# A change to a kernel

A Trainium2 kernel in raw Bass for eight cores. Each change is traced through the code before it is run; then its result is given, and at the end why.

## The inputs

From the reference program:

~~~python
D_MODEL = 2048
BATCH = 1
SEQ = 16384
DEPTH = 2
DEC_BATCH = 8
DEC_SEQ = 32
PAST_LEN = 1024
N_MIXERS = 2
N_CONV_LAYERS = (DEPTH + 1) // 2
N_POOL_LAYERS = DEPTH // 2
CONV_WIDTH = 3
CONV_HIST = CONV_WIDTH - 1
POOL_WINDOWS = (2, 4, 8, 16)
POOL_GROUPS = len(POOL_WINDOWS)
POOL_GC = D_MODEL // POOL_GROUPS
POOL_HIST = max(POOL_WINDOWS) - 1
D_FF = 4 * D_MODEL
EPS = 1e-6
def setup_inputs(seed: int = 0) -> dict:
    key = jax.random.key(seed)
    ks = jax.random.split(key, 16)
    f32 = jnp.float32
    D = D_MODEL
    return {
        "x_prompt": jax.random.normal(ks[0], (BATCH, SEQ, D), f32),
        "x_sample": jax.random.normal(ks[1], (DEC_BATCH, DEC_SEQ, D), f32),
        "cache_conv": jax.random.normal(ks[2], (N_CONV_LAYERS, DEC_BATCH, CONV_HIST, D), f32),
        "cache_pool": jax.random.normal(ks[3], (N_POOL_LAYERS, DEC_BATCH, POOL_HIST, D), f32),
        "mix_norm": 1.0 + 0.02 * jax.random.normal(ks[4], (DEPTH, D), f32),
        "ffn_norm": 1.0 + 0.02 * jax.random.normal(ks[5], (DEPTH, D), f32),
        "conv_w_in": jax.random.normal(ks[6], (N_CONV_LAYERS, D, 3 * D), f32) * D ** -0.5,
        "conv_w": jax.random.normal(ks[7], (N_CONV_LAYERS, CONV_WIDTH, D), f32) * CONV_WIDTH ** -0.5,
        "conv_w_out": jax.random.normal(ks[8], (N_CONV_LAYERS, D, D), f32) * D ** -0.5,
        "pool_w": jax.random.normal(ks[9], (N_POOL_LAYERS, POOL_GROUPS, POOL_GC, POOL_GC), f32) * POOL_GC ** -0.5,
        "pool_scale": 1.0 + 0.02 * jax.random.normal(ks[10], (N_POOL_LAYERS, D), f32),
        "ffn_w1": jax.random.normal(ks[11], (DEPTH, D, D_FF), f32) * D ** -0.5,
        "ffn_w2": jax.random.normal(ks[12], (DEPTH, D_FF, D), f32) * D_FF ** -0.5,
        "final_norm": 1.0 + 0.02 * jax.random.normal(ks[13], (D,), f32),
    }
~~~

## The kernel

This version passes the check below.

~~~python
import numpy as np
from contextlib import ExitStack
import concourse.bass as bass
import concourse.mybir as mybir
from concourse.bass_utils import run_bass_kernel_spmd
F32 = mybir.dt.float32
BF16 = mybir.dt.bfloat16
AF = mybir.ActivationFunctionType
ALU = mybir.AluOpType
D, DFF, NPC, NS = 2048, 8192, 2048, 32
NCORES = 8
KC, HG, NG, PGC = D // 128, 8, DFF // 1024, D // 512
CONV_HIST, POOL_HIST = 2, 15
HALO = CONV_HIST + POOL_HIST
EPS = 1e-6
WINDOWS = (2, 4, 8, 16)
P, T, W = 3, 700, 350
NB, NMAIN, NSQ, NRT, NQ, NXS = 8, 6, 8, 3, 3, 6
ZLAG = 4
NSLAB = 160
G_MIX0, G_MIX1, G_FFN0, G_FFN1, G_FIN, PSCALE, TAP = 0, 1, 2, 3, 4, 5, 6
NVEC = 9
GAIN = (G_MIX0, G_FFN0, G_MIX1, G_FFN1, G_FIN)
LASTP = HALO + NPC - 2 * T
SEGS = [[(0, T)], [(0, T)], [(0, LASTP), (LASTP, T - LASTP)]]
SAMP0 = LASTP
UW = T + 4
QH = 16 + POOL_HIST
QW = 2 * QH + W
SW = QW
NSTATE = 2 * HALO
def pieces(p, s):
    c0, c1 = s * W, (s + 1) * W
    return [(max(c0, a), min(c1, a + n) - max(c0, a), k)
            for k, (a, n) in enumerate(SEGS[p]) if a < c1 and c0 < a + n]
def make_items():
    out, due = [], []
    count = 0
    def put(item):
        out.append(item)
    def tile(item):
        nonlocal count
        put(item)
        count += 1
        while due and due[0][0] <= count:
            put(due.pop(0)[1])
    def later(lag, *new):
        for item in new:
            due.append((count + lag, item))
        due.sort(key=lambda d: d[0])
    def flush(i, s):
        for d in [d for d in due if d[1][0] in ("ss", "rc") and d[1][2:4] == (i, s)]:
            due.remove(d)
            put(d[1])
    def summed(p, i, s, m, lag):
        later(lag, ("ss", p, i, s, m))
        if m == KC - 1:
            later(lag + 2, ("rc", p, i, s))
    for s in range(2):
        for m in range(KC):
            put(("z0", 0, m, s))
            put(("ss", 0, 0, s, m))
        put(("rc", 0, 0, s))
    for p in range(P):
        n = 0
        for mp in range(KC // 2):
            for kind in (1, 2, 0):
                for s in range(2):
                    for j in range(2):
                        tile(("in", p, mp, kind, s, j))
                        n += 1
                        if p > 0 and n == 4:
                            flush(4, 1)
                        if p > 0 and 4 < n <= 4 + KC:
                            put(("fin", p - 1, n - 5, 1))
        for blk in range(2):
            for s in range(2):
                for m in range(8 * blk, 8 * blk + 8):
                    tile(("wo", p, m, s))
                    summed(p, 1, s, m, 3)
        for l in range(2):
            i = 2 * l + 1
            if l == 1:
                flush(3, 0)
            else:
                flush(1, 0)
            for n in range(2 * HG):
                tile(("h", p, l, n // HG, n % HG, 0))
                if l == 1 and n == 1:
                    flush(2, 1)
                for k in range(KC):
                    if l == 1 and n == 1 + 15 * k // KC:
                        tile(("pw", p, k, 1))
                        if k >= ZLAG:
                            summed(p, 3, 1, k - ZLAG, 3)
            if l == 1:
                put(("pwend", p, 1))
                for m in range(KC - ZLAG, KC):
                    summed(p, 3, 1, m, 3)
            flush(i, 1)
            for n in range(2 * HG):
                tile(("h", p, l, n // HG, n % HG, 1))
            for g in range(2, NG):
                for m in range(KC):
                    for s in range(2):
                        tile(("f", p, l, g - 2, m, s))
                for q in range(4):
                    for s in range(2):
                        for j in range(2):
                            tile(("h", p, l, g, 2 * q + j, s))
            norm = 2 if l == 0 else 4
            pools = {7 + 5 * k // 4: k for k in range(KC)} if l == 0 else {}
            for s in range(2):
                for n in range(2 * KC):
                    g, m = NG - 2 + n // KC, n % KC
                    tile(("f", p, l, g, m, s))
                    if g == NG - 1:
                        summed(p, norm, s, m, 6 if norm == 4 and s == 0 else 3)
                    if s == 0 and l == 1 and p < P - 1 and n < KC:
                        for b in range(2):
                            put(("z0", p + 1, n, b))
                            summed(p + 1, 0, b, n, 3)
                    if s == 1 and n in pools:
                        k = pools[n]
                        tile(("pw", p, k, 0))
                        if p == P - 1:
                            tile(("ph", p, k, 0))
                        if k >= ZLAG:
                            summed(p, 3, 0, k - ZLAG, 3)
                    if s == 1 and l == 1 and n >= 8 and n % 3 != 2:
                        k = (n - 8) - (n - 8 + 2) // 3
                        if k < KC:
                            put(("fin", p, k, 0))
                    if s == 1 and l == 0 and n == 28:
                        put(("pwend", p, 0))
                        for m in range(KC - ZLAG, KC):
                            summed(p, 3, 0, m, 3)
    flush(4, 1)
    for m in range(KC):
        put(("fin", P - 1, m, 1))
    return out
def slab_of(item):
    k = item[0]
    if k == "in":
        _, p, mp, kind, s, j = item
        return p * NSLAB + 3 * mp + (1, 2, 0).index(kind), j
    if k == "wo":
        _, p, m, s = item
        return p * NSLAB + 24 + m // 2, m % 2
    if k in ("h", "f"):
        _, p, l, g, a, s = item
        at = (8 * g - 4 if g > 1 else 4 * g) if k == "h" else (8 * g + 8 if g < NG - 2 else 4 * g + 32)
        n = p * NSLAB + 32 + 64 * l + at
        return (n + a // 2, a % 2) if k == "h" else (n + a // 4, a % 4)
    return None
ITEMS = make_items()
SLAB_LAST = {slab_of(it)[0]: it for it in ITEMS if slab_of(it)}
class Engine:
    def __init__(self, e):
        self.e, self.seen = e, {}
    def wait_ge(self, sem, value):
        if self.e is not None and self.seen.get(sem.name, 0) < value:
            self.seen[sem.name] = value
            self.e.wait_ge(sem, value)
class Skip:
    def __getattr__(self, name):
        return lambda *a, **k: self
def build_program():
    nc = bass.Bass("TRN2", target_bir_lowering=False)
    def dram(name, shape, kind="ExternalInput"):
        return nc.dram_tensor(name, shape, F32, kind=kind).ap()
    xin = dram("xin", [P, 128, KC, T])
    cvec = dram("cvec", [128, NVEC * KC])
    posv_d = dram("posv", [128, POOL_HIST])
    hist_d = dram("hist", [128, KC, HALO])
    w_all = dram("w_all", [NSLAB, 128, 4096])
    w_pool = dram("w_pool", [4, 128, 2048])
    y_out = dram("y_out", [P, 128, KC, T], kind="ExternalOutput")
    state_out = dram("state_out", [128, KC, NSTATE], kind="ExternalOutput")
    with ExitStack() as es:
        def sb(name, shape, dt):
            return es.enter_context(nc.sbuf_tensor(name, shape, dt))
        def semaphore(name):
            return es.enter_context(nc.semaphore(name))
        x = sb("x", [128, KC, T], F32)
        z = sb("z", [128, KC, T], BF16)
        scr = sb("scr", [128, 2 * HG, T], BF16)
        slabs = [sb(f"slab{i}", [128, 4096], BF16) for i in range(NB)]
        pslab = [sb(f"pslab{i}", [128, PGC, 512], BF16) for i in range(2)]
        mix = sb("mix", [128, 6 * UW], F32)
        cs, ub, cv = ([mix[:, (2 * a + j) * UW:(2 * a + j + 1) * UW] for j in range(2)] for a in range(3))
        xs = [mix[:, i * UW:i * UW + T] for i in range(NXS)]
        qb = [mix[:, i * QW:(i + 1) * QW] for i in range(NQ)]
        sm = [mix[:, NQ * QW + i * SW:NQ * QW + (i + 1) * SW] for i in range(2)]
        r0, r0sq, r = sb("r0", [128, T], F32), sb("r0sq", [128, T], F32), sb("r", [128, T], F32)
        rs = [sb(f"rs{s}", [128, W], F32) for s in range(2)]
        sq = [sb(f"sq{i}", [128, W], BF16) for i in range(NSQ)]
        rt = [sb(f"rt{i}", [128, W], F32) for i in range(NRT)]
        cvs = sb("cvs", [128, NVEC * KC], F32)
        ones = sb("ones", [128, 128], BF16)
        posv = sb("posv_sb", [128, POOL_HIST], F32)
        tab = sb("tab", [128, 4, POOL_HIST], F32)
        hist = sb("hist_sb", [128, KC, HALO], F32)
        zhb = sb("zhb", [128, KC, POOL_HIST], BF16)
        ut = sb("ut", [128, KC, CONV_HIST], F32)
        qt = sb("qt", [128, KC, POOL_HIST], F32)
        qh = sb("qh", [128, KC, POOL_HIST], F32)
        st = sb("st", [128, KC, NSTATE], F32)
        ps = es.enter_context(nc.psum_tensor("ps", [128, 8, 512], F32))
        mm_done = semaphore("mm_done")
        act_done = semaphore("act_done")
        dve_done = semaphore("dve_done")
        pool_done = semaphore("pool_done")
        const_in = semaphore("const_in")
        slab_full = [semaphore(f"slab_full{i}") for i in range(NB)]
        pslab_full = [semaphore(f"pslab_full{i}") for i in range(2)]
        x_in = [semaphore(f"x_in{i}") for i in range(8)]
        xs_in = [semaphore(f"xs_in{i}") for i in range(NXS)]
        y_sent = [semaphore(f"y_sent{s}") for s in range(2)]
        state_sent = semaphore("state_sent")
        at = {}
        bank = {}
        slot = {}
        def gv(i, m):
            return cvs[:, i * KC + m:i * KC + m + 1]
        def cols(s):
            return slice(s * W, (s + 1) * W)
        def source(p, m):
            return x[:, m, :] if p == 0 else xs[m % NXS]
        def source_in(p, m, s):
            if p == 0:
                return x_in[4 * s + m // 4], 16
            i = m % NXS
            return xs_in[i], 16 * ((p - 1) * -(-(KC - i) // NXS) + m // NXS + 1)
        def pslab_no(p, m, s):
            return 8 * p + 4 * s + m // PGC
        def q_pieces(p, s):
            got, o = [], 0
            for c, n, k in pieces(p, s):
                got.append((c, n, k, o + QH))
                o += QH + n
            return got
        def tensor(eng, e):
            done = n = 0
            users = {}
            def tick(inst, *names):
                nonlocal done
                inst.then_inc(mm_done, 1)
                done += 1
                for name in names:
                    at[name] = (mm_done, done)
            def tile(item):
                nonlocal n
                b = n % NMAIN
                if b in users:
                    eng.wait_ge(*at.get(("out",) + users[b], (dve_done, 0)))
                users[b], bank[item] = item, b
                n += 1
                return b
            def dense(item, view, j, rhs, nk, s):
                b = tile(item)
                for k in range(nk):
                    inst = e.matmul(ps[:, b, :W], view[:, k, j * 128:(j + 1) * 128], rhs[:, k, cols(s)],
                                    start=k == 0, stop=k == nk - 1)
                tick(inst, ("mm",) + item)
            eng.wait_ge(*at.get(("consts",), (dve_done, 0)))
            for it in ITEMS:
                kind, p = it[0], it[1]
                if kind in ("in", "wo", "h", "f"):
                    sl, j = slab_of(it)
                    s = it[4] if kind == "in" else it[-1]
                    eng.wait_ge(slab_full[sl % NB], 16 * (sl // NB + 1))
                if kind == "in":
                    eng.wait_ge(*at.get(("z0", p, KC - 1, s), (dve_done, 0)))
                    dense(it, slabs[sl % NB][:, :].rearrange("p (k n) -> p k n", k=KC), j, z, KC, s)
                elif kind == "wo":
                    eng.wait_ge(*at.get(("y", p, KC - 1, s), (dve_done, 0)))
                    dense(it, slabs[sl % NB][:, :].rearrange("p (k n) -> p k n", k=KC), j, scr, KC, s)
                elif kind == "h":
                    eng.wait_ge(*at.get(("z", p, 2 * it[2] + 1, KC - 1, s), (act_done, 0)))
                    dense(it, slabs[sl % NB][:, :].rearrange("p (k n) -> p k n", k=KC), j, z, KC, s)
                elif kind == "f":
                    l, g = it[2], it[3]
                    eng.wait_ge(*at.get(("h", p, l, g, HG - 1, s), (act_done, 0)))
                    dense(it, slabs[sl % NB][:, :].rearrange("p (k n) -> p k n", k=HG), j,
                          scr[:, (g % 2) * HG:(g % 2 + 1) * HG, :], HG, s)
                elif kind == "pw":
                    _, p, m, s = it
                    v, g = pslab_no(p, m, s), m // PGC
                    eng.wait_ge(pslab_full[v % 2], 16 * (v // 2 + 1))
                    eng.wait_ge(*at.get(("z", p, 2, 4 * g + 3, s), (act_done, 0)))
                    dense(it, pslab[v % 2], m % PGC, z[:, g * PGC:(g + 1) * PGC, :], PGC, s)
                elif kind == "ph":
                    _, p, m, s = it
                    v, g = pslab_no(p, m, s), m // PGC
                    b = tile(it)
                    for k in range(PGC):
                        inst = e.matmul(ps[:, b, :POOL_HIST], pslab[v % 2][:, k, (m % PGC) * 128:(m % PGC + 1) * 128],
                                        zhb[:, g * PGC + k, :], start=k == 0, stop=k == PGC - 1)
                    tick(inst, ("mm",) + it)
                elif kind == "ss":
                    _, p, i, s, m = it
                    if m == 0:
                        if ("ss", s) in users:
                            eng.wait_ge(*at.get(("rs",) + users["ss", s], (act_done, 0)))
                        users["ss", s] = (p, i, s)
                    eng.wait_ge(*at.get(("sq", p, i, m, s), (act_done, 0)))
                    tick(e.matmul(ps[:, 6 + s, :W], ones[:, :], sq[slot.get((p, i, m, s), 0)][:, :],
                                  start=m == 0, stop=m == KC - 1), ("ss", p, i, s, m))
        def scalar(eng, e):
            done = nsq = nq = 0
            squared = {}
            held = {}
            def tick(inst, *names):
                nonlocal done
                inst.then_inc(act_done, 1)
                done += 1
                for name in names:
                    at[name] = (act_done, done)
            def square(p, i, m, s, src):
                nonlocal nsq
                b = nsq % NSQ
                if b in squared:
                    eng.wait_ge(*at.get(("ss",) + squared[b], (mm_done, 0)))
                squared[b], slot[p, i, m, s] = (p, i, s, m), b
                nsq += 1
                tick(e.activation(out=sq[b][:, :], in_=src, func=AF.Square), ("sq", p, i, m, s))
            def next_norm(p, i, m, s):
                eng.wait_ge(*at.get(("x", p, i, m, s), (dve_done, 0)))
                if i < 4:
                    read = {1: ("in", p, KC // 2 - 1, 0, s, 1), 2: ("h", p, 0, NG - 1, HG - 1, s),
                            3: ("ph" if p == P - 1 and s == 0 else "pw", p, m // PGC * PGC + 3, s)}[i]
                    eng.wait_ge(*at.get(("mm",) + read, (mm_done, 0)))
                    tick(e.activation(out=z[:, m, cols(s)], in_=x[:, m, cols(s)], func=AF.Copy, scale=gv(GAIN[i], m)),
                         ("z", p, i, m, s))
                square(p, i, m, s, x[:, m, cols(s)])
            eng.wait_ge(const_in, 48)
            for it in ITEMS:
                kind, p = it[0], it[1]
                if kind == "z0":
                    _, p, m, s = it
                    eng.wait_ge(*source_in(p, m, s))
                    square(p, 0, m, s, source(p, m)[:, cols(s)])
                elif kind == "in" and it[3] == 2 and it[4] == 1:
                    _, p, mp, _, _, j = it
                    m, u = 2 * mp + j, ub[j]
                    eng.wait_ge(*at.get(("z0", p, KC - 1, 1), (dve_done, 0)))
                    eng.wait_ge(*at.get(("taps", p, mp - 1, j), (dve_done, 0)))
                    eng.wait_ge(*at.get(("consts",), (dve_done, 0)))
                    for k, (a, n) in enumerate(SEGS[p]):
                        tick(e.activation(out=u[:, a + 2 * k:a + 2 * k + 2], func=AF.Copy,
                                          in_=ut[:, m, :] if k == 0 else hist[:, m, 0:CONV_HIST]), ("u hist", p, m))
                    eng.wait_ge(*at.get(("u", p, mp, j, 1), (dve_done, 0)))
                    eng.wait_ge(*at.get(("y", p, m - 2, 1), (dve_done, 0)))
                    for k, (a, n) in enumerate(SEGS[p]):
                        o = a + 2 * (k + 1)
                        tick(e.activation(out=cv[j][:, a:a + n], in_=u[:, o:o + n], func=AF.Copy, scale=gv(TAP + 2, m)),
                             ("tap", p, mp, j))
                    end = SEGS[p][0][1]
                    eng.wait_ge(*at.get(("u hist", p, m), (act_done, 0)))
                    tick(e.activation(out=ut[:, m, :], in_=u[:, end:end + 2], func=AF.Copy), ("u read", p, mp, j))
                    if p == P - 1:
                        e.activation(out=st[:, m, 0:2], in_=u[:, end:end + 2], func=AF.Copy)
                        tick(e.activation(out=st[:, m, 2:4], in_=u[:, SAMP0 + NS + 2:SAMP0 + NS + 4], func=AF.Copy),
                             ("u read", p, mp, j))
                elif kind == "wo":
                    next_norm(p, 1, it[2], it[3])
                elif kind == "h":
                    _, p, l, g, hc, s = it
                    if g >= 2:
                        eng.wait_ge(*at.get(("mm", "f", p, l, g - 2, KC - 1, s), (mm_done, 0)))
                    elif l == 1:
                        eng.wait_ge(*at.get(("mm", "f", p, 0, NG - 2 + g, KC - 1, s), (mm_done, 0)))
                    else:
                        eng.wait_ge(*at.get(("mm", "wo", p, KC - 1, s), (mm_done, 0)))
                    eng.wait_ge(*at.get(("rt",) + it, (dve_done, 0)))
                    tick(e.activation(out=scr[:, (g % 2) * HG + hc, cols(s)], in_=rt[slot.get(it, 0)][:, :],
                                      func=AF.Square), it)
                elif kind == "f" and it[3] == NG - 1:
                    next_norm(p, 2 + 2 * it[2], it[4], it[5])
                elif kind == "pw":
                    _, p, m, s = it
                    b = slot.get(it, 0)
                    q = qb[b]
                    eng.wait_ge(*at.get(("y", p, KC - 1, 1), (dve_done, 0)))
                    if b in held and held[b][1] == p:
                        eng.wait_ge(*at.get(("x", p, 3) + held[b][2:], (dve_done, 0)))
                    held[b] = it
                    for c, n, k, o in q_pieces(p, s):
                        tick(e.activation(out=q[:, o - POOL_HIST:o], in_=qt[:, m, :] if k == 0 else qh[:, m, :],
                                          func=AF.Copy), ("q hist",) + it)
                    eng.wait_ge(*at.get(("q",) + it, (dve_done, 0)))
                    eng.wait_ge(*at.get(("q hist",) + it, (act_done, 0)))
                    c, n, k, o = q_pieces(p, s)[0]
                    tick(e.activation(out=qt[:, m, :], in_=q[:, o + n - POOL_HIST:o + n], func=AF.Copy),
                         ("q tail",) + it)
                    if m >= ZLAG:
                        next_norm(p, 3, m - ZLAG, s)
                elif kind == "pwend":
                    for m in range(KC - ZLAG, KC):
                        next_norm(p, 3, m, it[2])
                elif kind == "ph":
                    _, p, m, s = it
                    eng.wait_ge(*at.get(("mm",) + it, (mm_done, 0)))
                    tick(e.activation(out=qh[:, m, :], in_=ps[:, bank[it], :POOL_HIST], func=AF.Copy,
                                      scale=gv(PSCALE, m)), ("out",) + it)
                elif kind == "ss" and it[4] == KC - 1:
                    _, p, i, s, m = it
                    eng.wait_ge(*at.get(it, (mm_done, 0)))
                    if ("rs", s) in held:
                        eng.wait_ge(*at.get(("r",) + held["rs", s], (dve_done, 0)))
                    held["rs", s] = (p, i, s)
                    tick(e.activation(out=rs[s][:, :], in_=ps[:, 6 + s, :W], func=AF.Sqrt, scale=1.0 / D, bias=EPS),
                         ("rs", p, i, s))
        def vector(eng, e):
            done = nrt = nq = 0
            squared, pooled = {}, {}
            def tick(inst, *names):
                nonlocal done
                inst.then_inc(dve_done, 1)
                done += 1
                for name in names:
                    at[name] = (dve_done, done)
            def add_to_x(it, i, m, s):
                eng.wait_ge(*at.get(("mm",) + it, (mm_done, 0)))
                eng.wait_ge(dve_done, summed.get((m, s), 0))
                tick(e.tensor_tensor(out=x[:, m, cols(s)], in0=ps[:, bank[it], :W], in1=x[:, m, cols(s)], op=ALU.add),
                     ("x", it[1], i, m, s), ("out",) + it)
                summed[m, s] = done
            def taps(p, mp, j):
                m = 2 * mp + j
                eng.wait_ge(*at.get(("tap", p, mp, j), (act_done, 0)))
                for t in (1, 0):
                    for k, (a, n) in enumerate(SEGS[p]):
                        o = a + 2 * k + t
                        tick(e.scalar_tensor_tensor(out=cv[j][:, a:a + n], in0=ub[j][:, o:o + n], scalar=gv(TAP + t, m),
                                                    in1=cv[j][:, a:a + n], op0=ALU.mult, op1=ALU.add),
                             ("taps", p, mp, j))
                    eng.wait_ge(dve_done, done)
            def pool_end(p, m, s):
                b = pooled[m]
                eng.wait_ge(*at.get(("less", p, m, s), (pool_done, 0)))
                eng.wait_ge(dve_done, sums_done[m])
                for c, n, k, o in q_pieces(p, s):
                    tick(e.scalar_tensor_tensor(out=x[:, m, c:c + n], in0=sm[b][:, o:o + n], scalar=1.0 / WINDOWS[m // PGC],
                                                in1=x[:, m, c:c + n], op0=ALU.mult, op1=ALU.add), ("x", p, 3, m, s))
                summed[m, s] = done
            summed, sums_done = {}, {}
            tick(e.memset(ones[:, :], 1.0))
            tick(e.memset(ut[:, :, :], 0.0))
            tick(e.memset(qt[:, :, :], 0.0))
            eng.wait_ge(const_in, 48)
            tick(e.tensor_copy(out=zhb[:, :, :], in_=hist[:, :, CONV_HIST:]))
            for g, w in enumerate(WINDOWS):
                tick(e.tensor_scalar(out=tab[:, g, :], in0=posv[:, :], scalar1=float(w), scalar2=1.0 / w,
                                     op0=ALU.min, op1=ALU.mult))
            eng.wait_ge(dve_done, done)
            tick(e.reciprocal(out=tab[:, :, :], in_=tab[:, :, :]), ("consts",))
            for it in ITEMS:
                kind, p = it[0], it[1]
                if kind == "z0":
                    _, p, m, s = it
                    eng.wait_ge(*source_in(p, m, s))
                    eng.wait_ge(*at.get(("mm", "h", p - 1, 1, NG - 1, HG - 1, s), (mm_done, 0)))
                    tick(e.tensor_scalar(out=z[:, m, cols(s)], in0=source(p, m)[:, cols(s)], scalar1=gv(G_MIX0, m),
                                         scalar2=None, op0=ALU.mult), it)
                elif kind == "rc":
                    _, p, i, s = it
                    to = r0 if i == 0 else r
                    eng.wait_ge(*at.get(("rs", p, i, s), (act_done, 0)))
                    if i == 0:
                        eng.wait_ge(*at.get(("cvr", p - 1, KC // 2 - 1, 1), (pool_done, 0)))
                    tick(e.reciprocal(out=to[:, cols(s)], in_=rs[s][:, :]), ("r", p, i, s))
                    eng.wait_ge(dve_done, done)
                    if i == 0:
                        tick(e.tensor_tensor(out=r0sq[:, cols(s)], in0=r0[:, cols(s)], in1=r0[:, cols(s)], op=ALU.mult))
                        eng.wait_ge(dve_done, done)
                elif kind == "in":
                    _, p, mp, kd, s, j = it
                    b, m = bank.get(it, 0), 2 * mp + j
                    if kd == 0 and s == 0 and j == 0:
                        taps(p, mp, 1)
                    eng.wait_ge(*at.get(("mm",) + it, (mm_done, 0)))
                    if kd == 1:
                        eng.wait_ge(*at.get(("sq", p, 0, KC - 1, 1), (act_done, 0)))
                        tick(e.tensor_tensor(out=cs[j][:, cols(s)], in0=ps[:, b, :W], in1=r0sq[:, cols(s)], op=ALU.mult),
                             ("out",) + it, ("c", p, mp, s, j))
                    elif kd == 2:
                        eng.wait_ge(*at.get(("c", p, mp, s, j), (dve_done, 0)))
                        eng.wait_ge(*at.get(("u read", p, mp - 1, j), (act_done, 0)))
                        for c, n, k in pieces(p, s):
                            o = c + 2 * (k + 1)
                            tick(e.tensor_tensor(out=ub[j][:, o:o + n], in0=cs[j][:, c:c + n],
                                                 in1=ps[:, b, c - s * W:c - s * W + n], op=ALU.mult),
                                 ("out",) + it, ("u", p, mp, j, s))
                        if s == 1 and j == 1:
                            taps(p, mp, 0)
                    else:
                        eng.wait_ge(*at.get(("cvr", p, mp, j), (pool_done, 0)))
                        eng.wait_ge(*at.get(("mm", "f", p - 1, 1, NG - 1, KC - 1, 1), (mm_done, 0)))
                        tick(e.tensor_tensor(out=scr[:, m, cols(s)], in0=ps[:, b, :W], in1=cv[j][:, cols(s)], op=ALU.mult),
                             ("out",) + it, ("y", p, m, s))
                elif kind == "wo":
                    _, p, m, s = it
                    eng.wait_ge(x_in[4 * s + m // 4], 16 * (p + 1))
                    add_to_x(it, 1, m, s)
                elif kind == "h":
                    _, p, l, g, hc, s = it
                    b = nrt % NRT
                    eng.wait_ge(*at.get(("mm",) + it, (mm_done, 0)))
                    if b in squared:
                        eng.wait_ge(*at.get(squared[b], (act_done, 0)))
                    squared[b], slot[it] = it, b
                    nrt += 1
                    eng.wait_ge(*at.get(("r", p, 2 * l + 1, s), (dve_done, 0)))
                    tick(e.scalar_tensor_tensor(out=rt[b][:, :], in0=ps[:, bank.get(it, 0), :W], scalar=0.0, in1=r[:, cols(s)],
                                                op0=ALU.max, op1=ALU.mult), ("rt",) + it, ("out",) + it)
                elif kind == "f":
                    _, p, l, g, m, s = it
                    add_to_x(it, (2 + 2 * l) if g == NG - 1 else ("part", l, g), m, s)
                elif kind == "pw":
                    _, p, m, s = it
                    b, g = nq % NQ, m // PGC
                    w, q, sums = WINDOWS[g], qb[b], sm[nq % 2]
                    slot[it], pooled[m] = b, nq % 2
                    parts = q_pieces(p, s)
                    if nq % (2 * KC) >= NQ:
                        before = nq - NQ
                        before = ("pw", before // (2 * KC), before % KC, before // KC % 2)
                        eng.wait_ge(*at.get(("less",) + before[1:], (pool_done, 0)))
                        eng.wait_ge(*at.get(("q tail",) + before, (act_done, 0)))
                    nq += 1
                    if m < NQ:
                        eng.wait_ge(*at.get(("y", p, KC - 1, 1), (dve_done, 0)))
                        for c, n, k, o in parts:
                            tick(e.memset(q[:, o - QH:o - POOL_HIST], 0.0))
                    eng.wait_ge(*at.get(("r", p, 2, s), (dve_done, 0)))
                    if p == P - 1 and s == 1:
                        for to, c in ((2 * CONV_HIST, SAMP0), (2 * CONV_HIST + POOL_HIST, SAMP0 + NS)):
                            tick(e.scalar_tensor_tensor(out=st[:, m, to:to + POOL_HIST], in0=x[:, m, c - POOL_HIST:c],
                                                        scalar=gv(G_MIX1, m), in1=r[:, c - POOL_HIST:c],
                                                        op0=ALU.mult, op1=ALU.mult), ("pool state", m))
                    eng.wait_ge(*at.get(("mm",) + it, (mm_done, 0)))
                    for c, n, k, o in parts:
                        tick(e.scalar_tensor_tensor(out=q[:, o:o + n], in0=ps[:, bank.get(it, 0), c - s * W:c - s * W + n],
                                                    scalar=gv(PSCALE, m), in1=r[:, c:c + n], op0=ALU.mult, op1=ALU.mult),
                             ("out",) + it, ("q",) + it)
                    eng.wait_ge(*at.get(("q hist",) + it, (act_done, 0)))
                    eng.wait_ge(dve_done, done)
                    end = parts[-1][3] + parts[-1][1]
                    if g == 0:
                        tick(e.tensor_tensor(out=sums[:, QH:end], in0=q[:, QH:end], in1=q[:, QH - 1:end - 1], op=ALU.add))
                    else:
                        for c, n, k, o in parts:
                            a = o - POOL_HIST
                            tick(e.tensor_tensor_scan(out=sums[:, a:o + n], data0=q[:, a:o + n], data1=q[:, a - w:o + n - w],
                                                      initial=0.0, op0=ALU.add, op1=ALU.subtract))
                    if p == 0 and s == 0:
                        a = QH + HALO
                        eng.wait_ge(dve_done, done)
                        tick(e.tensor_tensor(out=sums[:, a:a + POOL_HIST], in0=sums[:, a:a + POOL_HIST], in1=tab[:, g, :],
                                             op=ALU.mult))
                    sums_done[m] = done
                    if m > 0:
                        pool_end(p, m - 1, s)
                elif kind == "pwend":
                    pool_end(p, KC - 1, it[2])
                elif kind == "fin":
                    _, p, m, s = it
                    eng.wait_ge(*at.get(("r", p, 4, s), (dve_done, 0)))
                    tick(e.scalar_tensor_tensor(out=x[:, m, cols(s)], in0=x[:, m, cols(s)], scalar=gv(G_FIN, m),
                                                in1=r[:, cols(s)], op0=ALU.mult, op1=ALU.mult), it)
        def gpsimd(eng, e):
            done = 0
            def tick(inst, *names):
                nonlocal done
                inst.then_inc(pool_done, 1)
                done += 1
                for name in names:
                    at[name] = (pool_done, done)
            def load(n):
                e.dma_start(out=slabs[n % NB][:, :], in_=w_all[n % NSLAB]).then_inc(slab_full[n % NB], 16)
            def load_pool(v):
                e.dma_start(out=pslab[v % 2][:, :, :], in_=w_pool[v % 4].rearrange("p (k n) -> p k n", k=PGC)).then_inc(
                    pslab_full[v % 2], 16)
            def scale(p, mp, j):
                eng.wait_ge(*at.get(("taps", p, mp, j), (dve_done, 0)))
                eng.wait_ge(*at.get(("r", p, 0, 1), (dve_done, 0)))
                tick(e.tensor_tensor(out=cv[j][:, 0:T], in0=cv[j][:, 0:T], in1=r0[:, :], op=ALU.mult), ("cvr", p, mp, j))
            for n in range(NB):
                load(n)
            for it in ITEMS:
                kind, p = it[0], it[1]
                if kind in ("in", "wo", "h", "f"):
                    n = slab_of(it)[0]
                    if it == SLAB_LAST[n] and n + NB < P * NSLAB:
                        eng.wait_ge(*at.get(("mm",) + it, (mm_done, 0)))
                        load(n + NB)
                if kind == "in" and it[3:] == (2, 1, 1):
                    scale(p, it[2], 0)
                elif kind == "in" and it[3:] == (0, 0, 0):
                    scale(p, it[2], 1)
                elif kind == "h" and it[2:] == (0, 2, 0, 0):
                    for v in range(2):
                        if p > 0:
                            eng.wait_ge(*at.get(("mm", "pw", p - 1, 4 * v + 11, 1), (mm_done, 0)))
                        load_pool(8 * p + v)
                elif kind == "pw":
                    _, p, m, s = it
                    v = pslab_no(p, m, s)
                    eng.wait_ge(*at.get(("q",) + it, (dve_done, 0)))
                    for c, n, k, o in q_pieces(p, s):
                        tick(e.tensor_tensor(out=x[:, m, c:c + n], in0=x[:, m, c:c + n], in1=qb[slot.get(it, 0)][:, o:o + n],
                                             op=ALU.subtract), ("less", p, m, s))
                    if m % PGC == PGC - 1 and v % 8 < 6 and not (p == P - 1 and s == 0):
                        load_pool(v + 2)
                elif kind == "ph":
                    _, p, m, s = it
                    v = pslab_no(p, m, s)
                    if m % PGC == PGC - 1 and v % 8 < 6:
                        eng.wait_ge(*at.get(("mm",) + it, (mm_done, 0)))
                        load_pool(v + 2)
        def sync(eng, e):
            e.dma_start(out=cvs[:, :], in_=cvec).then_inc(const_in, 16)
            e.dma_start(out=posv[:, :], in_=posv_d).then_inc(const_in, 16)
            e.dma_start(out=hist[:, :, :], in_=hist_d).then_inc(const_in, 16)
            def load_x(p, s):
                for q in range(4):
                    e.dma_start(out=x[:, 4 * q:4 * q + 4, cols(s)], in_=xin[p][:, 4 * q:4 * q + 4, cols(s)]).then_inc(
                        x_in[4 * s + q], 16)
            for s in range(2):
                load_x(0, s)
            for p in range(P):
                if p < P - 1:
                    eng.wait_ge(*at.get(("x", p, 3, KC - 1, 1), (dve_done, 0)))
                    eng.wait_ge(*at.get(("q tail", "pw", p, KC - 1, 1), (act_done, 0)))
                    for m in range(KC):
                        if m >= NXS:
                            eng.wait_ge(*at.get(("z0", p + 1, m - NXS, 1), (dve_done, 0)))
                            eng.wait_ge(*at.get(("sq", p + 1, 0, m - NXS, 1), (act_done, 0)))
                        e.dma_start(out=xs[m % NXS], in_=xin[p + 1][:, m, :]).then_inc(xs_in[m % NXS], 16)
                for s in range(2):
                    for q in range(4):
                        eng.wait_ge(*at.get(("fin", p, 4 * q + 3, s), (dve_done, 0)))
                        e.dma_start(out=y_out[p][:, 4 * q:4 * q + 4, cols(s)], in_=x[:, 4 * q:4 * q + 4, cols(s)]).then_inc(
                            y_sent[s], 16)
                if p < P - 1:
                    for s in range(2):
                        eng.wait_ge(y_sent[s], 64 * (p + 1))
                        load_x(p + 1, s)
            eng.wait_ge(*at.get(("u read", P - 1, KC // 2 - 1, 1), (act_done, 0)))
            eng.wait_ge(*at.get(("pool state", KC - 1), (dve_done, 0)))
            e.dma_start(out=state_out, in_=st[:, :, :]).then_inc(state_sent, 16)
            eng.wait_ge(state_sent, 16)
            for s in range(2):
                eng.wait_ge(y_sent[s], 64 * P)
        for _ in range(2):
            for program in (tensor, scalar, vector, gpsimd, sync):
                program(Engine(None), Skip())
        with nc.Block() as block:
            @block.tensor
            def _(e):
                tensor(Engine(e), e)
            @block.scalar
            def _(e):
                scalar(Engine(e), e)
            @block.vector
            def _(e):
                vector(Engine(e), e)
            @block.gpsimd
            def _(e):
                gpsimd(Engine(e), e)
            @block.sync
            def _(e):
                sync(Engine(e), e)
    return nc
def slab_weights(w_in, w_out, w1, w2):
    got = np.empty((NSLAB, 128, 4096), np.float32)
    def put(n, w):
        k = w.shape[0] // 128
        got[n] = w.reshape(k, 128, w.shape[1]).transpose(1, 0, 2).reshape(128, 4096)
    for it in ITEMS:
        if it[1] > 0 or slab_of(it) is None:
            continue
        n, j = slab_of(it)
        if j > 0 or it[-1 if it[0] != "in" else 4] > 0:
            continue
        if it[0] == "in":
            c = it[3] * D + it[2] * 256
            put(n, w_in[:, c:c + 256])
        elif it[0] == "wo":
            put(n, w_out[:, it[2] * 128:it[2] * 128 + 256])
        elif it[0] == "h":
            c = it[3] * 1024 + it[4] * 128
            put(n, w1[it[2]][:, c:c + 256])
        else:
            put(n, w2[it[2]][it[3] * 1024:(it[3] + 1) * 1024, it[4] * 128:it[4] * 128 + 512])
    return got
def host_inputs(core, x_prompt, x_sample, cache_conv, cache_pool, mix_norm, ffn_norm, conv_w,
                pool_scale, final_norm, w_all, w_pool):
    s0 = core * NPC
    frames = np.zeros((P * T, D), np.float32)
    lo = max(s0 - HALO, 0)
    frames[lo - (s0 - HALO):HALO + NPC] = x_prompt[0][lo:s0 + NPC]
    frames[HALO + NPC:HALO + NPC + NS] = x_sample[core]
    xin = frames.reshape(P, T, KC, 128).transpose(0, 3, 2, 1)
    vecs = [mix_norm[0], mix_norm[1], ffn_norm[0], ffn_norm[1], final_norm, pool_scale[0],
            conv_w[0, 0], conv_w[0, 1], conv_w[0, 2]]
    cvec = np.concatenate([v.reshape(KC, 128).T for v in vecs], axis=1)
    posv = np.broadcast_to((s0 + 1 + np.arange(POOL_HIST)).astype(np.float32)[None, :], (128, POOL_HIST))
    hist = np.concatenate([cache_conv[0, core], cache_pool[0, core]], axis=0).reshape(HALO, KC, 128).transpose(2, 1, 0)
    return {
        "xin": np.ascontiguousarray(xin),
        "cvec": np.ascontiguousarray(cvec, dtype=np.float32),
        "posv": np.ascontiguousarray(posv),
        "hist": np.ascontiguousarray(hist),
        "w_all": w_all,
        "w_pool": w_pool,
    }
_NC_CACHE = {}
def kernel(x_prompt, x_sample, cache_conv, cache_pool, mix_norm, ffn_norm, conv_w_in, conv_w, conv_w_out,
           pool_w, pool_scale, ffn_w1, ffn_w2, final_norm):
    if "nc" not in _NC_CACHE:
        _NC_CACHE["nc"] = build_program()
    def f32(a):
        return np.asarray(a, dtype=np.float32)
    w_all = slab_weights(f32(conv_w_in)[0], f32(conv_w_out)[0], f32(ffn_w1), f32(ffn_w2))
    w_pool = np.ascontiguousarray(f32(pool_w)[0].reshape(4, PGC, 128, 512).transpose(0, 2, 1, 3).reshape(4, 128, 2048))
    in_maps = [host_inputs(core, f32(x_prompt), f32(x_sample), f32(cache_conv), f32(cache_pool), f32(mix_norm),
                           f32(ffn_norm), f32(conv_w), f32(pool_scale), f32(final_norm), w_all, w_pool)
               for core in range(NCORES)]
    res = run_bass_kernel_spmd(_NC_CACHE["nc"], in_maps, core_ids=list(range(NCORES)))
    ys = [o["y_out"].transpose(0, 3, 2, 1).reshape(P * T, D) for o in res.results]
    states = [o["state_out"].transpose(2, 1, 0).reshape(NSTATE, D) for o in res.results]
    y_prompt = np.concatenate([y[HALO:HALO + NPC] for y in ys], axis=0)[None]
    y_sample = np.stack([y[HALO + NPC:HALO + NPC + NS] for y in ys], axis=0)
    conv_p = states[-1][0:2][None, None]
    conv_s = np.stack([a[2:4] for a in states], axis=0)[None]
    pool_p = states[-1][4:19][None, None]
    pool_s = np.stack([a[19:34] for a in states], axis=0)[None]
    return tuple(np.ascontiguousarray(a) for a in (y_prompt, y_sample, conv_p, pool_p, conv_s, pool_s))
~~~

## The check

Each version is built for the chip and then run in the instruction-level simulator with its race detector on. The run must end, and the outputs must be finite and agree with the reference within bounds. A version can fail by a data race, a semaphore race, a deadlock, NaN or inf, wrong values, a read of memory that it has not written, or a refusal by the build. The simulator fills memory that was never written with NaN and refuses most reads of bytes that still belong to an earlier tile. The race detector takes semaphore waits and drains, with what follows from them, as order. Queue order serves between TensorE's matmuls and transposes, except in the row-tile case below; on another engine it does not order a compute instruction's write after an earlier compute instruction's read, whatever the distance. It also counts as data races, when nothing orders them, two engines on one PSUM bank and 32-partition quadrant, reads included; two matmuls from different row tiles of one tiling mode into one bank and quadrant; and two Pool instructions in which different Q7 cores both read or both write the same 16 partitions, the cores being counted from each operand's start partition. A wait on an engine's compute instruction covers its earlier compute instructions. Most reads of SBUF or PSUM bytes last written under another tensor's name are refused, padding included.

## Change 1, to the kernel above

~~~diff
--- before.py
+++ after.py
@@ -89,14 +89,14 @@
                 if l == 1 and n == 1:
                     flush(2, 1)
                 for k in range(KC):
-                    if l == 1 and n == 1 + 15 * k // KC:
+                    if l == 1 and n == 1 + 13 * k // KC:
                         tile(("pw", p, k, 1))
                         if k >= ZLAG:
                             summed(p, 3, 1, k - ZLAG, 3)
-            if l == 1:
-                put(("pwend", p, 1))
-                for m in range(KC - ZLAG, KC):
-                    summed(p, 3, 1, m, 3)
+                if l == 1 and n == 14:
+                    put(("pwend", p, 1))
+                    for m in range(KC - ZLAG, KC):
+                        summed(p, 3, 1, m, 3)
             flush(i, 1)
             for n in range(2 * HG):
                 tile(("h", p, l, n // HG, n % HG, 1))
@@ -109,32 +109,39 @@
                         for j in range(2):
                             tile(("h", p, l, g, 2 * q + j, s))
             norm = 2 if l == 0 else 4
-            pools = {7 + 5 * k // 4: k for k in range(KC)} if l == 0 else {}
             for s in range(2):
-                for n in range(2 * KC):
-                    g, m = NG - 2 + n // KC, n % KC
-                    tile(("f", p, l, g, m, s))
-                    if g == NG - 1:
-                        summed(p, norm, s, m, 6 if norm == 4 and s == 0 else 3)
-                    if s == 0 and l == 1 and p < P - 1 and n < KC:
-                        for b in range(2):
-                            put(("z0", p + 1, n, b))
-                            summed(p + 1, 0, b, n, 3)
-                    if s == 1 and n in pools:
-                        k = pools[n]
-                        tile(("pw", p, k, 0))
-                        if p == P - 1:
-                            tile(("ph", p, k, 0))
-                        if k >= ZLAG:
-                            summed(p, 3, 0, k - ZLAG, 3)
-                    if s == 1 and l == 1 and n >= 8 and n % 3 != 2:
-                        k = (n - 8) - (n - 8 + 2) // 3
-                        if k < KC:
-                            put(("fin", p, k, 0))
-                    if s == 1 and l == 0 and n == 28:
-                        put(("pwend", p, 0))
-                        for m in range(KC - ZLAG, KC):
-                            summed(p, 3, 0, m, 3)
+                if (l, s) == (1, 0):
+                    for n in range(2 * KC):
+                        g, m = NG - 2 + n // KC, n % KC
+                        tile(("f", p, l, g, m, s))
+                        if g == NG - 1:
+                            summed(p, 4, s, m, 6)
+                        elif p < P - 1:
+                            for b in range(2):
+                                put(("z0", p + 1, n, b))
+                                summed(p + 1, 0, b, n, 3)
+                    continue
+                for m in range(KC):
+                    tile(("ff", p, l, NG - 1, m, s))
+                    summed(p, norm, s, m, 2)
+                    if s == 1 and m == 1 + l:
+                        flush(norm, 0)
+                    if s == 1 and l == 0:
+                        for k in range(KC):
+                            if m == 2 + 13 * k // KC:
+                                tile(("pw", p, k, 0))
+                                if p == P - 1:
+                                    tile(("ph", p, k, 0))
+                                if k >= ZLAG:
+                                    summed(p, 3, 0, k - ZLAG, 3)
+                        if m == KC - 1:
+                            put(("pwend", p, 0))
+                            for k in range(KC - ZLAG, KC):
+                                summed(p, 3, 0, k, 3)
+                    if s == 1 and l == 1 and m >= 3:
+                        for k in range(KC):
+                            if m == 3 + 12 * k // KC:
+                                put(("fin", p, k, 0))
     flush(4, 1)
     for m in range(KC):
         put(("fin", P - 1, m, 1))
@@ -147,14 +154,16 @@
     if k == "wo":
         _, p, m, s = item
         return p * NSLAB + 24 + m // 2, m % 2
-    if k in ("h", "f"):
+    if k in ("h", "f", "ff"):
         _, p, l, g, a, s = item
+        k = k[0]
         at = (8 * g - 4 if g > 1 else 4 * g) if k == "h" else (8 * g + 8 if g < NG - 2 else 4 * g + 32)
         n = p * NSLAB + 32 + 64 * l + at
         return (n + a // 2, a % 2) if k == "h" else (n + a // 4, a % 4)
     return None
 ITEMS = make_items()
 SLAB_LAST = {slab_of(it)[0]: it for it in ITEMS if slab_of(it)}
+SLAB_LAST.update({slab_of(it)[0] - 4: it for it in ITEMS if it[0] == "ff"})
 class Engine:
     def __init__(self, e):
         self.e, self.seen = e, {}
@@ -266,7 +275,7 @@
             eng.wait_ge(*at.get(("consts",), (dve_done, 0)))
             for it in ITEMS:
                 kind, p = it[0], it[1]
-                if kind in ("in", "wo", "h", "f"):
+                if kind in ("in", "wo", "h", "f", "ff"):
                     sl, j = slab_of(it)
                     s = it[4] if kind == "in" else it[-1]
                     eng.wait_ge(slab_full[sl % NB], 16 * (sl // NB + 1))
@@ -284,6 +293,18 @@
                     eng.wait_ge(*at.get(("h", p, l, g, HG - 1, s), (act_done, 0)))
                     dense(it, slabs[sl % NB][:, :].rearrange("p (k n) -> p k n", k=HG), j,
                           scr[:, (g % 2) * HG:(g % 2 + 1) * HG, :], HG, s)
+                elif kind == "ff":
+                    _, p, l, _, m, s = it
+                    b = tile(it)
+                    for g in (NG - 2, NG - 1):
+                        w = sl - 4 * (NG - 1 - g)
+                        eng.wait_ge(slab_full[w % NB], 16 * (w // NB + 1))
+                        eng.wait_ge(*at.get(("h", p, l, g, HG - 1, s), (act_done, 0)))
+                        for k in range(HG):
+                            inst = e.matmul(ps[:, b, :W], slabs[w % NB][:, k * 512 + j * 128:k * 512 + (j + 1) * 128],
+                                            scr[:, (g % 2) * HG + k, cols(s)],
+                                            start=(g, k) == (NG - 2, 0), stop=(g, k) == (NG - 1, HG - 1))
+                    tick(inst, ("mm",) + it)
                 elif kind == "pw":
                     _, p, m, s = it
                     v, g = pslab_no(p, m, s), m // PGC
@@ -370,13 +391,13 @@
                     if g >= 2:
                         eng.wait_ge(*at.get(("mm", "f", p, l, g - 2, KC - 1, s), (mm_done, 0)))
                     elif l == 1:
-                        eng.wait_ge(*at.get(("mm", "f", p, 0, NG - 2 + g, KC - 1, s), (mm_done, 0)))
+                        eng.wait_ge(*at.get(("mm", "ff", p, 0, NG - 1, KC - 1, s), (mm_done, 0)))
                     else:
                         eng.wait_ge(*at.get(("mm", "wo", p, KC - 1, s), (mm_done, 0)))
                     eng.wait_ge(*at.get(("rt",) + it, (dve_done, 0)))
                     tick(e.activation(out=scr[:, (g % 2) * HG + hc, cols(s)], in_=rt[slot.get(it, 0)][:, :],
                                       func=AF.Square), it)
-                elif kind == "f" and it[3] == NG - 1:
+                elif kind == "ff" or kind == "f" and it[3] == NG - 1:
                     next_norm(p, 2 + 2 * it[2], it[4], it[5])
                 elif kind == "pw":
                     _, p, m, s = it
@@ -497,7 +518,7 @@
                             taps(p, mp, 0)
                     else:
                         eng.wait_ge(*at.get(("cvr", p, mp, j), (pool_done, 0)))
-                        eng.wait_ge(*at.get(("mm", "f", p - 1, 1, NG - 1, KC - 1, 1), (mm_done, 0)))
+                        eng.wait_ge(*at.get(("mm", "ff", p - 1, 1, NG - 1, KC - 1, 1), (mm_done, 0)))
                         tick(e.tensor_tensor(out=scr[:, m, cols(s)], in0=ps[:, b, :W], in1=cv[j][:, cols(s)], op=ALU.mult),
                              ("out",) + it, ("y", p, m, s))
                 elif kind == "wo":
@@ -515,7 +536,7 @@
                     eng.wait_ge(*at.get(("r", p, 2 * l + 1, s), (dve_done, 0)))
                     tick(e.scalar_tensor_tensor(out=rt[b][:, :], in0=ps[:, bank.get(it, 0), :W], scalar=0.0, in1=r[:, cols(s)],
                                                 op0=ALU.max, op1=ALU.mult), ("rt",) + it, ("out",) + it)
-                elif kind == "f":
+                elif kind in ("f", "ff"):
                     _, p, l, g, m, s = it
                     add_to_x(it, (2 + 2 * l) if g == NG - 1 else ("part", l, g), m, s)
                 elif kind == "pw":
@@ -591,11 +612,11 @@
                 load(n)
             for it in ITEMS:
                 kind, p = it[0], it[1]
-                if kind in ("in", "wo", "h", "f"):
-                    n = slab_of(it)[0]
-                    if it == SLAB_LAST[n] and n + NB < P * NSLAB:
-                        eng.wait_ge(*at.get(("mm",) + it, (mm_done, 0)))
-                        load(n + NB)
+                if kind in ("in", "wo", "h", "f", "ff"):
+                    for n in (slab_of(it)[0] - 4, slab_of(it)[0]):
+                        if it == SLAB_LAST.get(n) and n + NB < P * NSLAB:
+                            eng.wait_ge(*at.get(("mm",) + it, (mm_done, 0)))
+                            load(n + NB)
                 if kind == "in" and it[3:] == (2, 1, 1):
                     scale(p, it[2], 0)
                 elif kind == "in" and it[3:] == (0, 0, 0):
@@ -694,7 +715,8 @@
             c = it[3] * 1024 + it[4] * 128
             put(n, w1[it[2]][:, c:c + 256])
         else:
-            put(n, w2[it[2]][it[3] * 1024:(it[3] + 1) * 1024, it[4] * 128:it[4] * 128 + 512])
+            for g in (NG - 2, NG - 1) if it[0] == "ff" else (it[3],):
+                put(n - 4 * (it[3] - g), w2[it[2]][g * 1024:(g + 1) * 1024, it[4] * 128:it[4] * 128 + 512])
     return got
 def host_inputs(core, x_prompt, x_sample, cache_conv, cache_pool, mix_norm, ffn_norm, conv_w,
                 pool_scale, final_norm, w_all, w_pool):
~~~

### Trace

**Step 1. Hunks in order.**
- Item order: `pw` for s=1 moves to `1 + 13 * k // KC`, and its `pwend` goes inside the h loop at n == 14.
- Tail: the g=6 and g=7 `f` tiles become one `ff` tile, except at (l, s) = (1, 0). `pw`/`ph` s=0, `pwend`, `fin` s=0 and a new `flush(norm, 0)` are re-placed.
- `slab_of`, `SLAB_LAST`: `ff` maps to the g=7 slab, and the slab four lower is released by the same item.
- Tensor: a 16-matmul group over two slabs and both halves of scr, in one bank.
- Scalar and vector: waits on the final `f` are renamed to `ff`; next_norm and add_to_x accept `ff`.
- Gpsimd: one item may load two slabs. Host: `ff` packs two slabs.

**Step 2. Slabs.** For g=6 `at` is 56..59, for g=7 60..63. With p=0, l=0 that is slabs 88..91 and 92..95, ring slots 0..3 and 4..7. Are all eight resident together? Slab 88+i is loaded when 80+i is last used; 80..83 are f g=5 and 84..87 are h g=7, all earlier items. `ff` m=0 takes w = 92 − 4 = 88, then 92; m=15 takes 91 and 95. The waits are `16 * (w // NB + 1)`, 192 for all eight, one load per slot per turn. The ring holds exactly what is needed.

Release: for l=0 the last `ff` of slab 92 is m=3, s=1; the update gives key 88 the same item. Gpsimd tests `n` = 88, then 92, waits on that `mm`, and loads 96 and 100. For l=1 the comprehension first gives key 152 an f s=0 item, and the update overwrites it with `ff` s=1, which follows all f s=0 in ITEMS. No slab is overwritten before its last reader. For other kinds `SLAB_LAST.get(n - 4)` is another item or None, so nothing loads twice. Load order becomes 96, 100, 97, 101; per slot it is unchanged, and h of the next layer finds every load issued by m=15.

**Step 3. The ff matmuls.** `k * 512 + j * 128` equals the old `(k n)` view with k=8, n=512. The operands are [128,128] and [128,350], bf16 in SBUF; the output is 350 fp32 in one bank. start is true only at (6, 0), stop only at (7, 7), and no other tile enters the bank between, so the flag rule in the Trainium skill's PSUM page holds. Both halves of scr are waited on through `("h", p, l, g, HG - 1, s)`; both h groups precede in ITEMS. `tile(it)` waits for the earlier user's `out`, and add_to_x gives `("out",) + it` for `ff`. `sl` and `j` come from the extended kind test.

**Step 4. Waits on removed names.** h with g >= 2 waits on f g−2, 0..5 at most, and those remain. h l=1, g=0 and 1 waits on `("mm", "ff", p, 0, NG - 1, KC - 1, s)`, which exists for both s. The y write waits on `ff` p−1, l=1, s=1; f s=0 of l=1 is earlier on TensorE, so that count covers its reads of scr. No surviving lookup falls to the zero default through a stale name.

**Step 5. ss groups in banks 6 and 7.** Could two norms interleave? l=0, s=0: if ff m=15 has count c, its ss is due at c+2 and rc at c+4. ff s=1 m=1 reaches c+2, emits the ss, and `flush(2, 0)` puts rc. The first `pw` is at m=2 and norm 3 begins at k=4, so norm 2 is closed in bank 6. For s=1, `flush(2, 1)` stands before the first pw of n=1. For l=1, z0 sums started under g=6 end by g=7 m=2, before ss(4,0,0) with lag 6 and before ss(4,1,0). At l=1, `flush(4, 0)` falls at m=2 and fin begins at m=3. The groups stay sequential per bank.

**Step 6. The eight sq slots.** A square waits for the ss of the square eight before; that ss must be an earlier item. At l=1, ff m=0 (count c+1) follows f m=8, whose ss was due at c−1. ff m=1 follows f m=9, due c; ff m=2 follows f m=10, due c+1, put after ff m=0. At `pwend` s=0 the pending ss are norm 2 m=15 and norm 3 m=11; four more make six. In the s=1 case pw 15 stands at n=13 and pwend at n=14, with at most a few pending. No cycle arises here.

**Step 7. Coverage of the loops.** `2 + 13 * k // KC` gives 2,2,3,4,5,6,6,7,8,9,10,10,11,12,13,14: every k once, in order, before pwend at m=15. `3 + 12 * k // KC` ends at 14. `1 + 13 * k // KC` ends at 13. Nothing is lost or doubled.

**Step 8. Pool mixing inside the ff loop.** Gpsimd subtracts from x[:, m, s=0] after `("q",)`. q waits on r(p,2,0), hence on all sixteen ss, hence on the Square reads of x; the z copies precede their squares on ScalarE, and the sq counts cover them. ff s=1 touches other columns. The q ring reuse waits on `less` and `q tail` of three pw earlier; two adjacent pw keep that. sm is guarded by `eng.wait_ge(dve_done, done)` before each sums write. z for norm 3 waits on the group's last `pw`, or `ph` in the last pass, both earlier items. qh is written at ph and first read at s=1, after bank-reuse waits on `out` have ordered it.

**Step 9. r and x.** rc(2,0) overwrites r columns 0..349 after rs, ss, sq and x ticks that follow every h s=0 read, so the VectorE write after read is ordered by semaphores. add_to_x waits on `summed[m, s]`, now f g=5's tick. fin s=0 waits on r(4,0), which follows the squares that read x.

**Step 10. Host.** `for g in (NG - 2, NG - 1) if ... else (it[3],)` parses as a conditional iterable. For l=0, ff s=0 writes slabs n−4 and n with rows 6144.. and 7168..; for l=1, f s=0 writes both. All 160 slabs are filled.

**Step 11. Weighing.** No fault survived. The riskiest new access is the load into the g=6 slots, closed by the `SLAB_LAST.update` key together with `eng.wait_ge(*at.get(("mm",) + it, ...))`. Next is the order of ss groups in bank 6, which step 5 found sequential. The forecast is that the version passes.

Verdict before the run: it passes the check (chance of passing: 92 in 100).

### Result

The version passed the check. It also gave the right result on a Trainium2 chip.

## Why change 1 passed

A near version deadlocked:

~~~text
DeadlockException: Deadlock detected!
simulate(): machine quiescent with 5 timeline(s) still parked — deadlock:
  Core 0: DVE waits for an instruction of its own.
  Core 0: DVE is stuck at I-40540 (EventSemaphore, just before kernel.py:564): dve_done (Sem102) is 547 and must be >= 551. DVE I-40542 (TensorScalarPtr, kernel.py:564) would add 1, but comes 2 instructions after this wait, on the same engine; 2778 more instructions would add to it.
[cut]
~~~

From that version to this one:

~~~diff
--- before.py
+++ after.py
@@ -125,4 +125,6 @@
                     tile(("ff", p, l, NG - 1, m, s))
                     summed(p, norm, s, m, 2)
+                    if s == 1 and m == 1 + l:
+                        flush(norm, 0)
                     if s == 1 and l == 0:
                         for k in range(KC):
@@ -296,9 +298,9 @@
                     b = tile(it)
                     for g in (NG - 2, NG - 1):
-                        n = sl - 4 * (NG - 1 - g)
-                        eng.wait_ge(slab_full[n % NB], 16 * (n // NB + 1))
+                        w = sl - 4 * (NG - 1 - g)
+                        eng.wait_ge(slab_full[w % NB], 16 * (w // NB + 1))
                         eng.wait_ge(*at.get(("h", p, l, g, HG - 1, s), (act_done, 0)))
                         for k in range(HG):
-                            inst = e.matmul(ps[:, b, :W], slabs[n % NB][:, k * 512 + j * 128:k * 512 + (j + 1) * 128],
+                            inst = e.matmul(ps[:, b, :W], slabs[w % NB][:, k * 512 + j * 128:k * 512 + (j + 1) * 128],
                                             scr[:, (g % 2) * HG + k, cols(s)],
                                             start=(g, k) == (NG - 2, 0), stop=(g, k) == (NG - 1, HG - 1))
~~~

The place that decides is the first `pw` of a pass, the fourth tile after the last s=0 `ff` tile of norm 2. VectorE runs the items in list order, and its `pw` branch waits on `("r", p, 2, s)`, a `dve_done` tick that its own `rc` branch makes. So `rc` must precede `pw` in `ITEMS`. Let the last s=0 `ff` tile have count c. With lag 2 its `ss` is due at c+2 and `rc` at c+4. The s=1 tiles m=0, 1, 2 reach c+3; `pw` k=0 is itself tile c+4, so `rc` would be put just after it. `flush(norm, 0)` at m=1 puts it before.

The near version lacks that flush. The other lines that differ rename `n` to `w`: in the near version that assignment overwrites the counter `n` from which `tile()` takes the bank. This changes bank choice only, since `tile()` still waits for the bank's earlier user; it moves no item in `ITEMS`, so it is not the fault reported. Counting `dve_done` in pass 0: 45 through the z0 stage, 173 after `in`, 205 after `wo`, 207 with norm 1's two `rc`, 335 after `h`, 527 after `f` g=0 to 5, 543 after s=0 `ff`, 546 after three s=1 `ff`, 547 after the memset in `pw`. The remaining `pw` ticks are 548, 549, 550; `rc` is 551. The message reads 547 and needs 551. I-40542 is the first missing tick, not the `rc`. The rule comes from the code and the message: an in-order engine cannot wait for its own later increment.

The trace in hindsight. The forecast was right. Step 5 decided it: it found `rc` due at c+4, saw that `flush(2, 0)` emits it at m=1, and placed "The first `pw` is at m=2". It asked this as a question of norms sharing bank 6, though, and did not name VectorE waiting on its own later `rc`; step 8 took the wait on r(p,2,0) as satisfied without that order. The result settles the doubts over slab release, sq slots and group order for this version. The `fin` case at l=1, which needs the same flush at m=2, has no failing run: not run.

To carry over. When a reschedule shortens the distance between a norm's last tile and its first consumer, count the delayed items and check that the reciprocal's item precedes every item on the same engine that waits for it.
